# A change to a kernel

A Trainium2 kernel in Tile for eight cores. Each change is traced through the code before it is run; then its result is given, and at the end why.

## The inputs

From the reference program:

~~~python
D_MODEL = 1024
BATCH = 1
SEQ = 256
DEPTH = 2
N_HEADS = 16
HEAD_DIM = D_MODEL // N_HEADS
D_FF = 4 * D_MODEL
N_MIXERS = 2
N_A_LAYERS = (DEPTH + 1) // 2
N_B_LAYERS = DEPTH // 2
NUM_BUCKETS = 32
MAX_DISTANCE = 128
MOBA_BLOCK = 256
MOBA_TOPK = 3
MOBA_Q_CHUNK = 64
DSA_Q_LORA = 256
DSA_KV_LORA = 256
IDX_HEADS = 8
IDX_DIM = 64
DSA_TOPK_MAX = 256
DSA_Q_CHUNK = 128
DSA_IN_DIM = DSA_Q_LORA + DSA_KV_LORA + IDX_DIM + IDX_HEADS
EPS = 1e-6
NEG = -1e30
kernel_name = "hybrid_moba_dsa_decoder"
_drawn_inputs = setup_float32
def setup_float32(seed: int = 0) -> dict:
    key = jax.random.key(0)
    ks = jax.random.split(key, 20)
    D, H, Dh = D_MODEL, N_HEADS, HEAD_DIM
    nrm = lambda k, shape, s: jax.random.normal(k, shape, jnp.float32) * s
    gain = lambda k, shape: 1.0 + 0.05 * jax.random.normal(k, shape, jnp.float32)
    return {
        "x": nrm(ks[0], (BATCH, SEQ, D), 1.0),
        "rel_bias": nrm(ks[1], (NUM_BUCKETS, H), 0.2),
        "ln_attn": gain(ks[2], (DEPTH, D)),
        "ln_mlp": gain(ks[3], (DEPTH, D)),
        "moba_w_qkv": nrm(ks[4], (N_A_LAYERS, D, 3 * D), D ** -0.5),
        "moba_w_o": nrm(ks[5], (N_A_LAYERS, D, D), D ** -0.5),
        "dsa_w_in": nrm(ks[6], (N_B_LAYERS, D, DSA_IN_DIM), D ** -0.5),
        "dsa_g_q": gain(ks[7], (N_B_LAYERS, DSA_Q_LORA)),
        "dsa_g_kv": gain(ks[8], (N_B_LAYERS, DSA_KV_LORA)),
        "dsa_w_uq": nrm(ks[9], (N_B_LAYERS, DSA_Q_LORA, H * Dh), DSA_Q_LORA ** -0.5),
        "dsa_w_qi": nrm(ks[10], (N_B_LAYERS, DSA_Q_LORA, IDX_HEADS * IDX_DIM), DSA_Q_LORA ** -0.5),
        "dsa_w_uk": nrm(ks[11], (N_B_LAYERS, H, Dh, DSA_KV_LORA), DSA_KV_LORA ** -0.5),
        "dsa_w_uv": nrm(ks[12], (N_B_LAYERS, H, DSA_KV_LORA, Dh), DSA_KV_LORA ** -0.5),
        "dsa_w_o": nrm(ks[13], (N_B_LAYERS, H * Dh, D), (H * Dh) ** -0.5),
        "mlp_w_up": nrm(ks[14], (DEPTH, D, D_FF), D ** -0.5),
        "mlp_w_down": nrm(ks[15], (DEPTH, D_FF, D), 0.5 * D_FF ** -0.5),
        "final_norm": gain(ks[16], (D,)),
    }
def setup_float32(seed=0):
    import zlib
    import numpy as np
    out = dict(_drawn_inputs(seed))
    spreads = {}
    factors = {'dsa_g_kv': 3.604}
    for name, (base, spread) in spreads.items():
        noise = np.random.default_rng([zlib.crc32(name.encode()), seed]).standard_normal(out[name].shape)
        drawn = base * np.exp(spread * noise) if base else spread * noise
        out[name] = __import__('jax').numpy.asarray(drawn.astype(out[name].dtype))
    for name, factor in factors.items():
        out[name] = (out[name] * factor).astype(out[name].dtype)
    return out
def setup_inputs():
    return {k: jnp.asarray(v).astype(jnp.bfloat16) for k, v in setup_float32(0).items()}
~~~

## The kernel

This version passes the check below. Parts that the changes do not touch are left out, as marked.

~~~python
import math
import ml_dtypes
import numpy as np
import concourse.bass as bass
from concourse import mybir
BF = mybir.dt.bfloat16
F32 = mybir.dt.float32
A = mybir.AluOpType
AF = mybir.ActivationFunctionType
AX = mybir.AxisListType.X
ALL8 = ("core_a", "core_b", "hbm")
G = [list(range(8))]
NEG = -1e30
EPS = 1e-6
def input_shard_spec():
    return {
        "moba_w_o": (None, None, ALL8),
        "mlp_w_up": (None, None, ALL8),
        "mlp_w_down": (None, ALL8, None),
    }
def _consts():
    eye = np.eye(128, dtype=np.float32)
    j128 = eye[::-1]
    j1 = np.zeros((128, 128), np.float32)
    for half in range(2):
# ... lines 26 to 29 left out
    rep[:32] = np.tile(np.eye(32, dtype=np.float32), (1, 4))
# ... lines 31 to 50 left out
def kernel(tc, ins, outs):
    nc = tc.nc
    E = mybir.EngineType
    with tc.manual_schedule(engines={E.PE, E.Activation, E.DVE}):
        _kernel(tc, nc, ins, outs[0])
def _kernel(tc, nc, ins, out):
# ... lines 57 to 62 left out
    tdram = nc.dram_tensor("bias_scratch", [16, 512], BF)
    tdram2 = nc.dram_tensor("bias_own", [2, 384], BF)
    mm = nc.tensor.matmul
    V, S, PL = nc.vector, nc.scalar, nc.gpsimd
    H2 = range(2)
    with tc.sbuf_pool(name="sb", bufs=1) as pool, tc.sbuf_pool(name="wk", bufs=2) as wk, \
            tc.psum_pool(name="ps", bufs=7) as pp:
        def ps(shape=(128, 512), dt=F32):
            return pp.tile(list(shape), dt, name="ps", tag="ps")
        def T(shape, dt, name, tag=None):
            return pool.tile(list(shape), dt, name=name, tag=tag or name)
        def W(shape, dt, name, bufs=2):
            return wk.tile(list(shape), dt, name=name, tag=name, bufs=bufs)
        def after(load, gate):
            tc.add_manual_dep(
                load.ins, gate.ins.name,
                mybir.DependencyInfo(mybir.DependencyClass.Sync, mybir.DependencyReason.DATA), reason="load order")
        def sync_load(o, i, gate=None):
            d_ = nc.sync.dma_start(out=o, in_=i)
            if gate is not None:
                after(d_, gate)
        zb = T([128, 512], BF, "zb")
        V.memset(zb[:], 0.0)
        pdum = pp.tile([128, 512], F32, name="pdum", tag="pdum", bufs=1)
        def keep_warm(n):
            for _ in range(n):
                mm(pdum[:], zb[:, 0:128], zb[:], start=True, stop=True)
        warm = T([128, 2], F32, "warm")
        V.memset(warm[:], 0.0)
        S.activation(warm[:, 1:2], warm[:, 0:1], AF.Exp)
        xt = [T([128, 1024], BF, f"xt{t}") for t in H2]
        sync_load(xt[0][:], x[0, 0:128, :])
        eyes = T([128, 256], BF, "eyes")
        sync_load(eyes[:], eyes_d[:])
        ident, j128 = eyes[:, 0:128], eyes[:, 128:256]
        rb = T([33, 16], BF, "rb")
        V.memset(rb[32:33], 1.0)
        nc.scalar.dma_start(out=rb[0:32], in_=ins["rel_bias"][:, :])
        oh = T([33, 512], BF, "oh")
        nc.scalar.dma_start(out=oh[:], in_=oh_d[:])
        gl = T([42, 128], BF, "gl")
        nc.scalar.dma_start(out=gl[0:16], in_=ins["ln_attn"][:, :].rearrange("l (k p) -> (l k) p", p=128))
        sync_load(xt[1][:], x[0, 128:256, :])
        pid = nc.sync.partition_id()
        pidv = nc.vector.partition_id()
        wqkv = [T([128, 8, 128], BF, f"wqkv{b}") for b in range(3)]
        def load_qkv(b, gate=None):
            sync_load(wqkv[b][:], ins["moba_w_qkv"][0][:, bass.ds(pid * 128 + b * 1024, 128)]
                      .rearrange("(k p) c -> p k c", p=128), gate)
        onesf = T([128, 128], F32, "onesf")
        V.memset(onesf[:], 1.0)
        mhalf = T([128, 2], F32, "mhalf")
        V.memset(mhalf[:], -0.5)
        epst = T([128, 1], F32, "epst")
        V.memset(epst[:], EPS)
        identf = T([128, 128], F32, "identf")
        V.tensor_copy(identf[:], ident)
        def rsqrt(dst, src):
            n, w = src.shape
            PL.tensor_tensor(dst, src, mhalf[0:n, 0:w], op=A.pow)
        rs = T([128, 2], F32, "rs")
        ss = T([128, 4], F32, "ss")
        pgl, ptb = ps([128, 42], BF), ps([2, 384])
        xp = [[ps([128, 8 // n, 128], BF) for _ in range(n)] for n in (4, 2)]
        gT = T([128, 42], F32, "gT")
        def transpose_x(t):
            for k in range(8):
                nc.tensor.transpose(xp[t][k % len(xp[t])][:, k // len(xp[t])], xt[t][:, k * 128:(k + 1) * 128], ident)
        def square_x(t):
            junk = W([128, 1024], BF, "junk", 1)
            S.activation(junk[:], xt[t][:], AF.Square, accum_out=ss[:, t:t + 1])
        def mean_x(t):
            V.tensor_scalar(ss[:, 2 + t:3 + t], ss[:, t:t + 1], 1.0 / 1024, EPS, op0=A.mult, op1=A.add)
            rsqrt(rs[:, t:t + 1], ss[:, 2 + t:3 + t])
        xT = [[(T([128, 128], BF, f"xh{t}{k}"), T([128, 128], BF, f"xl{t}{k}")) for k in range(8)] for t in H2]
        def split_hi(t, k):
            S.activation(xT[t][k][0][:], xp[t][k % len(xp[t])][:, k // len(xp[t])], AF.Copy, scale=gT[:, k:k + 1])
        def split_lo(t, k):
            V.scalar_tensor_tensor(xT[t][k][1][:], xp[t][k % len(xp[t])][:, k // len(xp[t])], gT[:, k:k + 1], xT[t][k][0][:],
                                   op0=A.mult, op1=A.subtract)
        QT, KT, Vv = [None] * 2, [None] * 2, [None] * 2
        rbc, rd = [None] * 2, [None] * 2
        def row_scale_v(t):
            rd[t] = W([128, 128], F32, "rd")
            V.tensor_scalar(rd[t][:], identf[:], rs[:, t:t + 1], None, op0=A.mult)
        prow = [None] * 2
        def row_scale_mm(t):
            mm(prow[t][:], onesf[:], rd[t][:], start=True, stop=True)
        def row_scale_copy(t):
            rbc[t] = T([128, 128], F32, f"rbc{t}")
            S.copy(rbc[t][:], prow[t][:])
        def project(b, t):
            p = ps([128, 128])
            for k in range(8):
                for e in H2:
                    if b < 2:
                        mm(p[:], wqkv[b][:, k], xT[t][k][e][:], start=k + e == 0, stop=k + e == 8)
                    else:
                        mm(p[:], xT[t][k][e][:], wqkv[2][:, k], start=k + e == 0, stop=k + e == 8)
            return p
        def finish(b, t, p):
            v = T([128, 128], F32, f"qkv{b}{t}")
            if b == 0:
                V.scalar_tensor_tensor(v[:], p[:], 0.125, rbc[t][:], op0=A.mult, op1=A.mult)
                QT[t] = v
            elif b == 1:
                V.tensor_tensor(v[:], p[:], rbc[t][:], op=A.mult)
                KT[t] = v
            else:
                S.activation(v[:], p[:], AF.Copy, scale=rs[:, t:t + 1])
                Vv[t] = v
# ... lines 174 to 190 left out
        def sm_max(t, h, pS):
            nk = 128 * (t + 1)
            V.reduce_max(nms[t][:, h:h + 1], pS[h][:, :nk], axis=AX, negate=True)
        def sm_exp(t, h, pS):
            nk = 128 * (t + 1)
            S.activation(Ps[t][h][:, :nk], pS[h][:, :nk], AF.Exp, bias=nms[t][:, h:h + 1],
                         accum_out=nms[t][:, 2 + h:3 + h])
        def sm_norm(t, h):
            nk = 128 * (t + 1)
            V.reciprocal(nms[t][:, 4 + h:5 + h], nms[t][:, 2 + h:3 + h])
            V.tensor_scalar(Ps[t][h][:, :nk], Ps[t][h][:, :nk], nms[t][:, 4 + h:5 + h], None, op0=A.mult)
        def transpose_p(t):
            for h in H2:
                p = ps([128, 2, 128])
                for kt in range(t + 1):
                    nc.tensor.transpose(p[:, kt], Ps[t][h][:, kt * 128:(kt + 1) * 128], identf[:])
                if h:
                    S.copy(PTs[t][:, h, :t + 1], p[:, :t + 1])
                else:
                    V.tensor_copy(PTs[t][:, h, :t + 1], p[:, :t + 1])
        oTa = []
        def attend(t):
            po = ps([128, 128])
            for h in H2:
                hs = slice(h * 64, h * 64 + 64)
                for kt in range(t + 1):
                    mm(po[hs], Vv[kt][:, hs], PTs[t][:, h, kt], start=kt == 0, stop=kt == t)
            oT = T([128, 2, 128], BF, f"oT{t}")
            S.copy(oT[:, 0], po[:])
            V.tensor_tensor(oT[:, 1], po[:], oT[:, 0], op=A.subtract)
            oa = T([128, 8, 2, 128], BF, f"oTa{t}")
            with tc.collective(replica_groups=G, shared_outs=[oa[:]], sems=1, stream=f"half{t}") as cc:
                inc = cc.remote_dma_broadcast_einops(oa[:], oT[:], remote_sem=cc.sems[0],
                                                     repeat="R p e f -> S p R e f")
                cc.wait_inc(cc.sems[0], inc, acquire=[oa[:]])
            oTa.append(oa)
        keep_warm(3)
        square_x(0)
        transpose_x(0)
        load_qkv(0)
        load_qkv(1)
        rb2 = T([33, 2], BF, "rb2")
        V.tensor_copy(rb2[:], rb[:, bass.ds(pidv * 2, 2)])
        mm(ptb[:], rb2[:], oh[:, 0:384], start=True, stop=True)
        nc.tensor.transpose(pgl[:, 0:16], gl[0:16], ident[0:16, 0:16])
        mean_x(0)
        V.tensor_copy(gT[:, 0:16], pgl[:, 0:16])
        tb2 = T([2, 384], BF, "tb2")
        tcopy = V.tensor_copy(tb2[:], ptb[:])
        nc.sync.dma_start(out=tdram2[:, :], in_=tb2[:])
        transpose_x(1)
        load_qkv(2, tcopy)
        for h in H2:
            s_ = tdram2[h:h + 1, 0:256].copy()
            s_ = bass.AP(tensor=s_.tensor, offset=s_.offset, ap=[[1, 128], [1, 256]])
            nc.sync.dma_start(out=strip[:, h], in_=s_)
        xo = T([128, 2, 128], BF, "xo")
        sync_load(xo[:], x[0][:, bass.ds(pid * 128, 128)].rearrange("(t p) c -> p t c", p=128), tcopy)
        wo1 = T([128, 8, 128], BF, "wo1")
        sync_load(wo1[:], ins["moba_w_o"][0].rearrange("(k p) c -> p k c", p=128), tcopy)
        sync_load(gl[16:32], ins["ln_mlp"][:, :].rearrange("l (k p) -> (l k) p", p=128), tcopy)
        sync_load(gl[32:40], ins["final_norm"][:].rearrange("(k p) -> k p", p=128), tcopy)
        sync_load(gl[40:42], ins["dsa_g_q"][0].rearrange("(k p) -> k p", p=128), tcopy)
        wup = [T([128, 8, 512], BF, f"wup{l}") for l in H2]
        wdn = [T([128, 4, 1024], BF, f"wdn{l}") for l in H2]
        def load_up(l, gate):
            for k in range(4):
                sync_load(wup[l][:, 2 * k:2 * k + 2], ins["mlp_w_up"][l][256 * k:256 * (k + 1), :]
                          .rearrange("(k p) c -> p k c", p=128), gate)
        def load_down(l, gate, js=range(4)):
            for j in js:
                sync_load(wdn[l][:, j], ins["mlp_w_down"][l][128 * j:128 * (j + 1), :], gate)
# ... lines 263 to 265 left out
            split_lo(0, k)
            if k == 1:
                row_scale_v(0)
                row_scale_mm(0)
            if k == 5:
                row_scale_copy(0)
        keep_warm(2)
        p = project(0, 0)
        square_x(1)
        finish(0, 0, p)
        split_hi(1, 0)
        split_hi(1, 1)
        split_lo(1, 0)
# ... lines 279 to 288 left out
        pS, _ = scores(0)
# ... lines 290 to 322 left out
            sm_max(1, h, pS)
            sm_exp(1, h, pS)
        load_up(0, tcopy)
        load_down(0, tcopy, (0, 1))
        load_down(0, s1_mm, (2, 3))
        sm_norm(1, 0)
        sm_norm(1, 1)
        def split_x(src, gcol, i, t):
            xs = T([128, 2, 128], BF, f"xs{i}{t}")
            S.activation(xs[:, 0], src, AF.Copy, scale=gcol)
            V.scalar_tensor_tensor(xs[:, 1], src, gcol, xs[:, 0], op0=A.mult, op1=A.subtract)
            return xs
        def gather_x(xs, i, t):
            xa = T([128, 8, 2, 128], BF, f"xa{i}{t}")
            with tc.collective(replica_groups=G, shared_outs=[xa[:]], sems=1, stream=f"half{t}") as cc:
                inc = cc.remote_dma_broadcast_einops(xa[:], xs[:], remote_sem=cc.sems[0], repeat="R p e f -> S p R e f")
                cc.wait_inc(cc.sems[0], inc, acquire=[xa[:]])
            return xa
        def sum_x(xT_, i, t):
            sq = W([128, 128], F32, "sq")
            S.activation(sq[:], xT_, AF.Square)
            p = ps([1, 128])
            mm(p[:], onesf[:, 0:1], sq[:], start=True, stop=True)
            s1 = T([1, 128], F32, f"s1{i}{t}")
            S.copy(s1[:], p[:])
            s8 = T([8, 128], F32, f"s8{i}{t}")
            so = [s8[:]]
            xw = None
            if i:
                xw = T([128, 8, 16], F32, f"xw{t}")
                so.append(xw[:])
            with tc.collective(replica_groups=G, shared_outs=so, sems=len(so), stream=f"sums{t}") as cc:
                inc2 = cc.remote_dma_broadcast_einops(s8[:], s1[:], remote_sem=cc.sems[0], repeat="R p f -> S (R p) f")
                if i:
                    inc3 = cc.remote_dma_broadcast_einops(
                        xw[:], xT_.rearrange("p (s t) -> p s t", s=8), remote_sem=cc.sems[1],
                        rearrange="R p S t -> S p R t")
                cc.wait_inc(cc.sems[0], inc2, acquire=[s8[:]])
                if i:
                    cc.wait_inc(cc.sems[1], inc3, acquire=[xw[:]])
            return s8, xw
        x1a, s81 = [None] * 2, [None] * 2
        pa = [T([128, 9, 128], F32, f"pa{t}") for t in H2]
        def out_proj(t):
            p = ps([128, 128])
            mm(p[:], xo[:, t], ident, start=True, stop=False)
            for k in range(8):
                for e in H2:
                    mm(p[:], wo1[:, k], oTa[t][:, k, e], start=False, stop=k + e == 8)
            xs = split_x(p[:], gown[:, 0:1], 0, t)
            V.tensor_copy(pa[t][:, 8], p[:])
            x1a[t] = gather_x(xs, 0, t)
        out_proj(0)
        transpose_p(1)
        attend(1)
        s81[0], _ = sum_x(pa[0][:, 8], 0, 0)
        keep_warm(3)
        hT = []
        r2bc = []
        def up0(t, j2):
            p = ps([128, 2, 128])
            for j in H2:
                for k in range(8):
                    for e in H2:
                        c0 = (2 * j2 + j) * 128
                        last = mm(p[:, j], wup[0][:, k, c0:c0 + 128], x1a[t][:, k, e],
                                  start=k + e == 0, stop=k + e == 8)
            js = slice(2 * j2, 2 * j2 + 2)
            hh = hT[t]
            r = W([128, 2, 128], F32, "r")
            S.activation(r[:], p[:], AF.Relu)
            S.activation(hh[:, js, 0], r[:], AF.Square)
            r2 = W([128, 2, 128], F32, "r2")
            V.tensor_tensor(r2[:], r[:], r[:], op=A.mult)
            V.tensor_tensor(hh[:, js, 1], r2[:], hh[:, js, 0], op=A.subtract)
            return last
        def norm2(t):
            p = ps([128, 128])
            mm(p[:], onesf[0:8, :], s81[t][:], start=True, stop=True)
            v = T([128, 128], F32, f"r2bc{t}")
            V.tensor_scalar(v[:], p[:], 1.0 / 1024, EPS, op0=A.mult, op1=A.add)
            V.reciprocal(v[:], v[:])
            r2bc.append(v)
        for t in H2:
            hT.append(T([128, 4, 2, 128], BF, f"hT{t}"))
        gate1a = up0(0, 0)
        out_proj(1)
        x3p = T([128, 2, 2, 8, 64], BF, "x3p", tag="oTa0")
        V.memset(x3p[:].rearrange("p e t m n -> p (e t m n)"), 0.0)
        gate1 = up0(0, 1)
        s81[1], _ = sum_x(pa[1][:, 8], 0, 1)
        win = T([128, 8, 584], BF, "win")
        for k in range(4):
            sync_load(win[:, 2 * k:2 * k + 2], ins["dsa_w_in"][0][256 * k:256 * (k + 1), :]
                      .rearrange("(k p) c -> p k c", p=128), gate1)
        cp = T([128, 576], BF, "cp")
        j1, rep, blk = cp[:, 0:128], cp[0:32, 128:256], cp[0:64, 256:320]
# ... lines 420 to 426 left out
        gk = T([128, 2], BF, "gk")
        sync_load(gk[:], ins["dsa_g_kv"][0].rearrange("(p b) -> p b", b=2), gate1)
        wuq = T([128, 2, 1024], BF, "wuq")
        for c in H2:
            sync_load(wuq[:, c], ins["dsa_w_uq"][0][128 * c:128 * (c + 1), :], gate1)
        wuk = T([128, 8, 256], BF, "wuk")
        for c in H2:
            sync_load(wuk[:, 4 * c:4 * c + 4], ins["dsa_w_uk"][0][8 * c:8 * c + 8]
                      .rearrange("(j a) d c -> (a d) j c", a=2), gate1)
        norm2(0)
        up0(1, 0)
        p = ps([16, 512])
        mm(p[:], rb[:], oh[:], start=True, stop=True)
        tb = T([16, 512], BF, "tb")
        V.tensor_copy(tb[:], p[:])
        nc.sync.dma_start(out=tdram[:, :], in_=tb[:])
        b1 = T([128, 4, 256], BF, "b1")
        for half in H2:
            for g in range(4):
                s_ = tdram[4 * g:4 * g + 1, bass.ds(240 - 128 * half - pid * 16, 256)].copy()
                s_ = bass.AP(tensor=s_.tensor, offset=s_.offset, ap=[[512, 4], [1, 16], [1, 256]])
                nc.sync.dma_start(out=b1[half * 64:(half + 1) * 64, g], in_=s_)
        up0(1, 1)
        norm2(1)
        def down0(t, n):
            p = ps([128, 2, 128])
            for m2 in H2:
                m = 2 * n + m2
                for j in range(4):
                    for e in H2:
                        last = mm(p[:, m2], wdn[0][:, j, m * 128:(m + 1) * 128], hT[t][:, j, e],
                                  start=j + e == 0, stop=j + e == 4)
            V.tensor_tensor(prs[t][:, 2 * n:2 * n + 2], p[:],
                            r2bc[t][:].unsqueeze(1).broadcast_to((128, 2, 128)), op=A.mult)
            return last
        def exchange0(t):
            q = pa[t]
            with tc.collective(replica_groups=G, shared_outs=[q[:, 0:8]], sems=1, stream=f"half{t}") as cc:
                inc = cc.remote_dma_broadcast_einops(q[:, 0:8], prs[t][:], remote_sem=cc.sems[0],
                                                     rearrange="R p S f -> S p R f")
                cc.wait_inc(cc.sems[0], inc, acquire=[q[:, 0:8]])
        prs = [T([128, 8, 128], F32, f"pr{t}") for t in H2]
        for n in range(4):
            down0(0, n)
        exchange0(0)
        x2T = [T([128, 128], F32, f"x2T{t}") for t in H2]
        def reduce2(t, a_, b_):
            V.tensor_reduce(x2T[t][:, a_:b_], pa[t][:, :, a_:b_].rearrange("p r f -> p f r"), axis=AX, op=A.add)
        down0(1, 0)
# ... lines 476 to 486 left out
        gk8 = T([128, 2], F32, "gk8")
# ... lines 488 to 490 left out
        for a_ in H2:
# ... lines 492 to 496 left out
        kiT, kd, pss, ckv = [None] * 2, [None] * 2, [None] * 2, [None] * 2
        ckvT = T([128, 2, 256], BF, "ckvT")
        def key_index(t):
            p = ps([128, 128])
            key_index_mm(t, p, range(8))
            key_index_fin(t, p)
        def key_index_mm(t, p, ks):
            for k in ks:
                for e in H2:
                    g_ = mm(p[:], wki[:, k].rearrange("p a d -> p (a d)"), x2a[t][:, k, e],
                            start=k + e == 0, stop=k + e == 8)
            return g_
        def key_index_fin(t, p):
            v = T([128, 128], F32, f"kiT{t}")
            S.copy(v[:], p[:])
            kiT[t] = v
        def key_norm(t):
            p = ps([128, 1])
            mm(p[:], s82[t][:], onesf[0:8, 0:1], start=True, stop=True)
            r = T([128, 4], F32, f"rk{t}")
            V.tensor_scalar(r[:, 0:1], p[:], 1.0 / 1024, EPS, op0=A.mult, op1=A.add)
            rsqrt(r[:, 1:2], r[:, 0:1])
            pss[t] = r
        def key_diag(t):
            d = T([128, 128], F32, f"kd{t}")
            V.tensor_scalar(d[:], identf[:], pss[t][:, 1:2], None, op0=A.mult)
            kd[t] = d
        def inv_norm(dst, ssq, mx, tmp):
            PL.tensor_scalar(tmp[0], ssq, 1.0 / 256, None, op0=A.mult)
            PL.tensor_scalar(tmp[1], mx, EPS, None, op0=A.mult)
            PL.tensor_tensor(tmp[0], tmp[0], tmp[1], op=A.add)
            rsqrt(dst, tmp[0])
        def latent_mm(t):
            p = ps([128, 256])
            for k in range(8):
                mm(p[:], x2a[t][:, k, 0], win[:, k, 256:512], start=k == 0, stop=k == 7)
            return p
        def latent_sq(t, p):
            sq = W([128, 256], F32, "sqk", 1)
            a = T([128, 4], F32, f"sk{t}")
            S.activation(sq[:], p[:], AF.Square, accum_out=a[:, 0:1])
            inv_norm(a[:, 3:4], a[:, 0:1], pss[t][:, 0:1], (a[:, 1:2], a[:, 2:3]))
            return a
        def latent_fin(t, p, a):
            v = T([128, 256], BF, f"ckv{t}")
            S.activation(v[:], p[:], AF.Copy, scale=a[:, 3:4])
            ckv[t] = v
        def latent_t(t):
            p = ps([128, 2, 128], BF)
            for c in H2:
                nc.tensor.transpose(p[:, c], ckv[t][:, c::2], ident)
            S.copy(ckvT[:, :, t * 128:(t + 1) * 128], p[:])
        x2o = T([128, 8, 2, 32], BF, "x2o")
        s8o = T([8, 32], F32, "s8o")
        def own(t):
            V.tensor_copy(x2o[:, :, :, t * 16:(t + 1) * 16], x2a[t][:, :, :, bass.ds(pidv * 16, 16)])
        for h in H2:
            reduce2(1, 64 * h, 64 * h + 64)
        x2a[1] = gather_x(split_x(x2T[1][:], gown[:, 1:2], 1, 1), 1, 1)
        own(0)
        key_index(0)
        pk0 = latent_mm(0)
        s82[1], xw[1] = sum_x(x2T[1][:], 1, 1)
        key_norm(0)
        a0 = latent_sq(0, pk0)
        V.tensor_copy(s8o[:, 0:16], s82[0][:, bass.ds(pidv * 16, 16)])
        keep_warm(8)
        own(1)
        key_diag(0)
        pq = []
        for c in H2:
            p = ps([128, 32])
            for k in range(8):
                for e in H2:
                    mm(p[:], win[:, k, c * 128:(c + 1) * 128], x2o[:, k, e], start=k + e == 0, stop=k + e == 8)
            pq.append(p)
        cqT = T([128, 2, 2, 32], BF, "cqT")
        for c in H2:
# ... lines 575 to 619 left out
        for t in H2:
# ... lines 621 to 625 left out
            s_ = T([128, 32], F32, f"scT{t}")
            V.tensor_reduce(s_[:], rl[:].rearrange("p a (j q) -> p q (a j)", q=32), axis=AX, op=A.add)
            s4 = T([128, 4, 32], F32, f"scR{t}")
            V.tensor_copy(s4[:], s_[:].unsqueeze(1).broadcast_to((128, 4, 32)))
            scT.append(s4)
        key_diag(1)
        pct = ps([32, 256])
        for k in range(4):
            mm(pct[:], x2o[:, k, 0], win[:, k, 0:256], start=k == 0, stop=False, skip_group_check=True)
        for t in H2:
            mm(psc[:, t * 128:(t + 1) * 128], scT[t][:].rearrange("p r q -> p (r q)"), kd[t][:],
               start=False, stop=t == 1, skip_group_check=True)
        for k in range(4, 8):
            mm(pct[:], x2o[:, k, 0], win[:, k, 0:256], start=False, stop=k == 7, skip_group_check=True)
        pmx = ps([32, 1])
        mm(pmx[:], s8o[:], onesf[0:8, 0:1], start=True, stop=True)
        sw = [T([128, 256], F32, "sw0"), T([128, 256], F32, "sw1")]
        m8 = T([128, 8, 8], F32, "m8")
        cur = psc
        for i in range(8):
            V.max(m8[:, i], cur[:])
            V.match_replace(sw[i % 2][:], m8[:, i], cur[:], -3e38)
            cur = sw[i % 2]
        unsel = T([128, 256], BF, "unsel")
        V.tensor_scalar(unsel[:], cur[:], -2e38, -NEG, op0=A.is_gt, op1=A.mult)
        sqc = T([32, 256], F32, "sqc")
        a = T([32, 8], F32, "sq_")
        S.activation(sqc[:], pct[:], AF.Square, accum_out=a[:, 0:1])
        S.activation(a[:, 1:2], pmx[:], AF.Copy, scale=1.0 / 1024, bias=EPS)
        inv_norm(a[:, 4:5], a[:, 0:1], a[:, 1:2], (a[:, 2:3], a[:, 3:4]))
        latent_fin(0, pk0, a0)
        x2w = T([128, 8, 32], F32, "x2w")
        for t in H2:
            S.copy(x2w[:, :, t * 16:(t + 1) * 16], xw[t][:])
        pk1 = latent_mm(1)
        cqn = T([32, 256], BF, "cqn")
        S.activation(cqn[:], pct[:], AF.Copy, scale=a[:, 4:5])
        a1 = latent_sq(1, pk1)
        latent_t(0)
# ... lines 665 to 677 left out
        latent_fin(1, pk1, a1)
        keep_warm(2)
        qlT = T([128, 2, 8, 2, 32], BF, "qlT", tag="wqkv1")
        for a_ in H2:
            p = ps([128, 2, 8, 32])
            for c in H2:
                for j in range(8):
                    mm(p[:, c, j], wuk[a_ * 64:(a_ + 1) * 64, j, c::2],
                       qnT[a_ * 64:(a_ + 1) * 64, j], start=True, stop=True)
            for c in H2:
                S.activation(qlT[:, c, :, a_], p[:, c], AF.Copy, scale=gk8[:, c:c + 1])
        keep_warm(4)
        latent_t(1)
        qlTf = qlT[:].rearrange("p c j a q -> p c (j a q)")
        p3 = []
        for mh in H2:
            p = ps([128, 4, 32])
            mm(p[:].rearrange("p m t -> p (m t)"), identf[:], x2w[:, 4 * mh:4 * mh + 4].rearrange("p m t -> p (m t)"),
               start=True, stop=False, skip_group_check=True)
            p3.append(p)
        pl, Pg = [], []
# ... lines 699 to 706 left out
        for g in range(4):
            L = W([128, 256], F32, "L", 4)
            V.tensor_tensor_reduce(out=L[:], in0=pl[g][:], in1=unsel[:], scale=1.0, scalar=3e38,
                                   op0=A.add, op1=A.min, accum_out=nm[:, g:g + 1])
            P = W([128, 256], BF, "Pb", 4)
# ... lines 712 to 715 left out
        o2T = T([128, 8, 32], BF, "o2T")
        def norm_p(g):
            V.reciprocal(nm[:, 8 + g:9 + g], nm[:, 4 + g:5 + g])
            V.tensor_scalar(Pg[g][:], Pg[g][:], nm[:, 8 + g:9 + g], None, op0=A.mult)
        def trans_p(g):
            pt = ps([128, 2, 128], BF)
            for t in H2:
                nc.tensor.transpose(pt[:, t], Pg[g][:, t * 128:(t + 1) * 128], ident)
            if g % 2:
                V.tensor_copy(P2T[:, :, g], pt[:])
            else:
                S.copy(P2T[:, :, g], pt[:])
        def mix(gp):
            fs = slice(gp * 256, gp * 256 + 256)
            for c in H2:
                p = ps([128, 256])
                for t in H2:
                    mm(p[:], ckv[t][:, c::2], P2T[:, t].rearrange("p g r -> p (g r)")[:, fs],
                       start=t == 0, stop=t == 1)
                if c:
                    S.activation(olT[:, c, fs], p[:], AF.Copy, scale=gkf[:, c:c + 1])
                else:
                    V.tensor_scalar(olT[:, c, fs], p[:], gkf[:, c:c + 1], None, op0=A.mult)
        def heads(gp):
            p = ps([128, 4, 32])
            for h in range(8 * gp, 8 * gp + 8):
                a_, j = h % 2, h // 2
                for c in H2:
                    mm(p[a_ * 64:(a_ + 1) * 64, j - 4 * gp], wuv[:, h, c], olT[:, c, h * 32:(h + 1) * 32],
                       start=c == 0, stop=c == 1)
            V.tensor_copy(o2T[:, 4 * gp:4 * gp + 4], p[:])
        def project2(kh, mh):
            for m in range(4):
                for k in range(4 * kh, 4 * kh + 4):
                    mm(p3[mh][:, m], wo2[:, k, (4 * mh + m) * 128:(4 * mh + m + 1) * 128], o2T[:, k],
                       start=False, stop=kh == 1 and k == 7, skip_group_check=True)
        norm_p(0)
        trans_p(0)
        norm_p(1)
        trans_p(1)
        norm_p(2)
        mix(0)
        norm_p(3)
        trans_p(2)
        trans_p(3)
        heads(0)
        mix(1)
        project2(0, 0)
        project2(0, 1)
        heads(1)
        project2(1, 0)
        x3a = []
        x3q = x3p[:].rearrange("p e t m (i c) -> p e t m i c", c=4)
        sq = T([128, 8, 32], F32, "tsq")
        def send_x3(mh):
            x3s = T([128, 4, 32], BF, f"x3s{mh}")
            V.tensor_tensor(x3s[:], p3[mh][:],
                            gT[:, 24 + 4 * mh:28 + 4 * mh].unsqueeze(2).broadcast_to((128, 4, 32)), op=A.mult)
            xa = T([128, 8, 4, 32], BF, f"x3a{mh}", tag=f"xa0{mh}")
            with tc.collective(replica_groups=G, shared_outs=[xa[:]], sems=1, stream=f"half{mh}") as cc:
                inc = cc.remote_dma_broadcast_einops(xa[:], x3s[:], remote_sem=cc.sems[0],
                                                     repeat="R p e f -> S p R e f")
                cc.wait_inc(cc.sems[0], inc, acquire=[xa[:]])
            x3a.append(xa)
        def spread_x3(mh):
            S.activation(sq[:, 4 * mh:4 * mh + 4], p3[mh][:], AF.Square)
            for c in (2 * mh, 2 * mh + 1):
                m0 = 2 * (c % 2)
                src = p3[mh][:, m0:m0 + 2].rearrange("p m (t i) -> p t m i", t=2)
                S.copy(x3q[:, 0, :, 2 * c:2 * c + 2, :, c], src)
                V.tensor_tensor(x3q[:, 1, :, 2 * c:2 * c + 2, :, c], src, x3q[:, 0, :, 2 * c:2 * c + 2, :, c],
                                op=A.subtract)
        p4 = [ps([64, 256]) for _ in H2]
        def residual(t):
            for m in range(8):
                for e in H2:
                    mm(p4[t][:, (m % 2) * 128:(m % 2 + 1) * 128], x3p[:, e, t, m], ident,
                       start=m + e == 0, stop=False, skip_group_check=True)
        send_x3(0)
        project2(1, 1)
        send_x3(1)
        for mh in H2:
# ... lines 798 to 800 left out
        r3g = T([128, 2], F32, "r3g")
        def norm3():
            sr = T([128, 32], F32, "tsr")
            V.tensor_reduce(sr[:], sq[:].rearrange("p m t -> p t m"), axis=AX, op=A.add)
            p = ps([16, 2])
            for t in H2:
                mm(p[:, t:t + 1], sr[:, t * 16:(t + 1) * 16], onesf[:, 0:1], start=True, stop=True)
            r3 = T([16, 2], F32, "r3")
            V.tensor_scalar(r3[:], p[:], 1.0 / 1024, EPS, op0=A.mult, op1=A.add)
            V.reciprocal(r3[:], r3[:])
            with tc.collective(replica_groups=G, shared_outs=[r3g[:]], sems=1, stream="norm") as cc:
                inc = cc.remote_dma_broadcast_einops(r3g[:], r3[:], remote_sem=cc.sems[0], repeat="R p f -> S (R p) f")
                cc.wait_inc(cc.sems[0], inc, acquire=[r3g[:]])
        h1 = T([128, 4, 256], BF, "h1", tag="hT0")
        pj = [ps([128, 256]) for _ in range(4)]
        for mh in H2:
            if mh:
                norm3()
            for j in range(4):
                for k in range(4):
                    mm(pj[j][:], wup[1][:, 4 * mh + k, j * 128:(j + 1) * 128],
                       x3a[mh][:, :, k].rearrange("p r (t i) -> p t r i", t=2),
                       start=mh + k == 0, stop=mh + k == 4)
        for j in range(4):
            r = W([128, 256], F32, "r")
            S.activation(r[:], pj[j][:], AF.Relu)
            V.tensor_tensor(h1[:, j], r[:], r[:], op=A.mult)
        residual(0)
        blkf = T([64, 64], F32, "blkf")
        V.tensor_copy(blkf[:], blk)
        pa1 = []
        for t in H2:
            pr1 = T([128, 1024], BF, f"pr1{t}", tag=f"pr{t}")
            for nh in H2:
                pq_ = [ps([128, 256]), ps([128, 256])]
                for n2 in H2:
                    for j in range(4):
                        c0 = nh * 512 + n2 * 256
                        mm(pq_[n2][:], h1[:, j, t * 128:(t + 1) * 128], wdn[1][:, j, c0:c0 + 256],
                           start=j == 0, stop=j == 3)
                S.activation(pr1[:, nh * 512:nh * 512 + 256], pq_[0][:], AF.Copy, scale=r3g[:, t:t + 1])
                V.tensor_scalar(pr1[:, nh * 512 + 256:nh * 512 + 512], pq_[1][:], r3g[:, t:t + 1], None, op0=A.mult)
            q = T([128, 1024], BF, f"pa1{t}", tag=f"xt{t}")
            with tc.collective(replica_groups=G, shared_outs=[q[:]], sems=1, stream=f"half{t}") as cc:
                inc = cc.remote_dma_broadcast_einops(q[:], pr1[:], remote_sem=cc.sems[0],
                                                     rearrange="R (S q) f -> S (R q) f")
                cc.wait_inc(cc.sems[0], inc, acquire=[q[:]])
            pa1.append(q)
        residual(1)
        for t in H2:
            for c in range(4):
                mm(p4[t][:], sel[:, c], pa1[t][:, c * 256:(c + 1) * 256], start=False, stop=c == 3,
                   skip_group_check=True)
            sq4 = T([64, 256], F32, f"sq4{t}")
            r4 = T([64, 4], F32, f"r4{t}")
            S.activation(sq4[:], p4[t][:], AF.Square, accum_out=r4[:, 0:1])
            p = ps([64, 1])
            mm(p[:], blkf[:], r4[:, 0:1], start=True, stop=True)
# ... lines 859 to 863 left out
            with tc.collective(replica_groups=G, shared_outs=[ya[:]], sems=1, stream=f"half{t}") as cc:
                inc = cc.remote_dma_broadcast_einops(ya[:], yt[:], remote_sem=cc.sems[0], repeat="R p f -> S p R f")
                cc.wait_inc(cc.sems[0], inc, acquire=[ya[:]])
            eng = nc.scalar if t else nc.sync
            eng.dma_start(out=out[0][t * 128:(t + 1) * 128, :]
                          .rearrange("(r i) (c f) -> (i c) r f", r=8, c=4), in_=ya[:])
~~~

## The check

Each version is built for the chip and then run in the instruction-level simulator with its race detector on. The run must end, and the outputs must be finite and agree with the reference within bounds. A version can fail by a data race, a semaphore race, a deadlock, NaN or inf, wrong values, a read of memory that it has not written, or a refusal by the build. The simulator fills memory that was never written with NaN and refuses most reads of bytes that still belong to an earlier tile. Tile gives a tile its slot at its first write; tiles of one tag take their slots in the order in which the code first writes them, while other ready work may be reordered; a deadlock over slots is found when the kernel is built. The race detector takes semaphore waits and drains, with what follows from them, as order. Queue order serves between TensorE's matmuls and transposes, except in the row-tile case below; on another engine it does not order a compute instruction's write after an earlier compute instruction's read, whatever the distance. It also counts as data races, when nothing orders them, two engines on one PSUM bank and 32-partition quadrant, reads included; two matmuls from different row tiles of one tiling mode into one bank and quadrant; and two Pool instructions in which different Q7 cores both read or both write the same 16 partitions, the cores being counted from each operand's start partition. A wait on an engine's compute instruction covers its earlier compute instructions. Most reads of SBUF or PSUM bytes last written under another tensor's name are refused, padding included.

## Change 1, to the kernel above

~~~diff
--- before.py
+++ after.py
@@ -98,10 +98,10 @@
         rb = T([33, 16], BF, "rb")
         V.memset(rb[32:33], 1.0)
         nc.scalar.dma_start(out=rb[0:32], in_=ins["rel_bias"][:, :])
+        gl = T([42, 128], BF, "gl")
+        nc.scalar.dma_start(out=gl[0:16], in_=ins["ln_attn"][:, :].rearrange("l (k p) -> (l k) p", p=128))
         oh = T([33, 512], BF, "oh")
         nc.scalar.dma_start(out=oh[:], in_=oh_d[:])
-        gl = T([42, 128], BF, "gl")
-        nc.scalar.dma_start(out=gl[0:16], in_=ins["ln_attn"][:, :].rearrange("l (k p) -> (l k) p", p=128))
         sync_load(xt[1][:], x[0, 128:256, :])
         pid = nc.sync.partition_id()
         pidv = nc.vector.partition_id()
@@ -130,9 +130,9 @@
                 nc.tensor.transpose(xp[t][k % len(xp[t])][:, k // len(xp[t])], xt[t][:, k * 128:(k + 1) * 128], ident)
         def square_x(t):
             junk = W([128, 1024], BF, "junk", 1)
-            S.activation(junk[:], xt[t][:], AF.Square, accum_out=ss[:, t:t + 1])
+            S.activation(junk[:], xt[t][:], AF.Square, scale=1.0 / 32, accum_out=ss[:, t:t + 1])
         def mean_x(t):
-            V.tensor_scalar(ss[:, 2 + t:3 + t], ss[:, t:t + 1], 1.0 / 1024, EPS, op0=A.mult, op1=A.add)
+            PL.tensor_scalar(ss[:, 2 + t:3 + t], ss[:, t:t + 1], EPS, None, op0=A.add)
             rsqrt(rs[:, t:t + 1], ss[:, 2 + t:3 + t])
         xT = [[(T([128, 128], BF, f"xh{t}{k}"), T([128, 128], BF, f"xl{t}{k}")) for k in range(8)] for t in H2]
         def split_hi(t, k):
@@ -224,21 +224,22 @@
                                                      repeat="R p e f -> S p R e f")
                 cc.wait_inc(cc.sems[0], inc, acquire=[oa[:]])
             oTa.append(oa)
-        keep_warm(3)
+        keep_warm(5)
         square_x(0)
         transpose_x(0)
         load_qkv(0)
         load_qkv(1)
         rb2 = T([33, 2], BF, "rb2")
         V.tensor_copy(rb2[:], rb[:, bass.ds(pidv * 2, 2)])
+        nc.tensor.transpose(pgl[:, 0:16], gl[0:16], ident[0:16, 0:16])
         mm(ptb[:], rb2[:], oh[:, 0:384], start=True, stop=True)
-        nc.tensor.transpose(pgl[:, 0:16], gl[0:16], ident[0:16, 0:16])
+        V.tensor_copy(gT[:, 0:16], pgl[:, 0:16])
         mean_x(0)
-        V.tensor_copy(gT[:, 0:16], pgl[:, 0:16])
         tb2 = T([2, 384], BF, "tb2")
         tcopy = V.tensor_copy(tb2[:], ptb[:])
         nc.sync.dma_start(out=tdram2[:, :], in_=tb2[:])
         transpose_x(1)
+        keep_warm(2)
         load_qkv(2, tcopy)
         for h in H2:
             s_ = tdram2[h:h + 1, 0:256].copy()
@@ -269,7 +270,6 @@
                 row_scale_mm(0)
             if k == 5:
                 row_scale_copy(0)
-        keep_warm(2)
         p = project(0, 0)
         square_x(1)
         finish(0, 0, p)
@@ -326,7 +326,6 @@
         load_down(0, tcopy, (0, 1))
         load_down(0, s1_mm, (2, 3))
         sm_norm(1, 0)
-        sm_norm(1, 1)
         def split_x(src, gcol, i, t):
             xs = T([128, 2, 128], BF, f"xs{i}{t}")
             S.activation(xs[:, 0], src, AF.Copy, scale=gcol)
@@ -370,13 +369,15 @@
                 for e in H2:
                     mm(p[:], wo1[:, k], oTa[t][:, k, e], start=False, stop=k + e == 8)
             xs = split_x(p[:], gown[:, 0:1], 0, t)
+            if t == 0:
+                sm_norm(1, 1)
             V.tensor_copy(pa[t][:, 8], p[:])
             x1a[t] = gather_x(xs, 0, t)
         out_proj(0)
         transpose_p(1)
         attend(1)
+        keep_warm(3)
         s81[0], _ = sum_x(pa[0][:, 8], 0, 0)
-        keep_warm(3)
         hT = []
         r2bc = []
         def up0(t, j2):
@@ -410,7 +411,6 @@
         x3p = T([128, 2, 2, 8, 64], BF, "x3p", tag="oTa0")
         V.memset(x3p[:].rearrange("p e t m n -> p (e t m n)"), 0.0)
         gate1 = up0(0, 1)
-        s81[1], _ = sum_x(pa[1][:, 8], 0, 1)
         win = T([128, 8, 584], BF, "win")
         for k in range(4):
             sync_load(win[:, 2 * k:2 * k + 2], ins["dsa_w_in"][0][256 * k:256 * (k + 1), :]
@@ -434,7 +434,6 @@
             sync_load(wuk[:, 4 * c:4 * c + 4], ins["dsa_w_uk"][0][8 * c:8 * c + 8]
                       .rearrange("(j a) d c -> (a d) j c", a=2), gate1)
         norm2(0)
-        up0(1, 0)
         p = ps([16, 512])
         mm(p[:], rb[:], oh[:], start=True, stop=True)
         tb = T([16, 512], BF, "tb")
@@ -446,6 +445,8 @@
                 s_ = tdram[4 * g:4 * g + 1, bass.ds(240 - 128 * half - pid * 16, 256)].copy()
                 s_ = bass.AP(tensor=s_.tensor, offset=s_.offset, ap=[[512, 4], [1, 16], [1, 256]])
                 nc.sync.dma_start(out=b1[half * 64:(half + 1) * 64, g], in_=s_)
+        up0(1, 0)
+        s81[1], _ = sum_x(pa[1][:, 8], 0, 1)
         up0(1, 1)
         norm2(1)
         def down0(t, n):
@@ -516,16 +517,15 @@
             r = T([128, 4], F32, f"rk{t}")
             V.tensor_scalar(r[:, 0:1], p[:], 1.0 / 1024, EPS, op0=A.mult, op1=A.add)
             rsqrt(r[:, 1:2], r[:, 0:1])
+            PL.tensor_scalar(r[:, 2:3], r[:, 0:1], EPS, None, op0=A.mult)
             pss[t] = r
         def key_diag(t):
             d = T([128, 128], F32, f"kd{t}")
-            V.tensor_scalar(d[:], identf[:], pss[t][:, 1:2], None, op0=A.mult)
+            S.activation(d[:], identf[:], AF.Copy, scale=pss[t][:, 1:2])
             kd[t] = d
-        def inv_norm(dst, ssq, mx, tmp):
-            PL.tensor_scalar(tmp[0], ssq, 1.0 / 256, None, op0=A.mult)
-            PL.tensor_scalar(tmp[1], mx, EPS, None, op0=A.mult)
-            PL.tensor_tensor(tmp[0], tmp[0], tmp[1], op=A.add)
-            rsqrt(dst, tmp[0])
+        def inv_norm(dst, msq, emx):
+            PL.tensor_tensor(msq, msq, emx, op=A.add)
+            rsqrt(dst, msq)
         def latent_mm(t):
             p = ps([128, 256])
             for k in range(8):
@@ -534,8 +534,8 @@
         def latent_sq(t, p):
             sq = W([128, 256], F32, "sqk", 1)
             a = T([128, 4], F32, f"sk{t}")
-            S.activation(sq[:], p[:], AF.Square, accum_out=a[:, 0:1])
-            inv_norm(a[:, 3:4], a[:, 0:1], pss[t][:, 0:1], (a[:, 1:2], a[:, 2:3]))
+            S.activation(sq[:], p[:], AF.Square, scale=1.0 / 16, accum_out=a[:, 0:1])
+            inv_norm(a[:, 3:4], a[:, 0:1], pss[t][:, 2:3])
             return a
         def latent_fin(t, p, a):
             v = T([128, 256], BF, f"ckv{t}")
@@ -545,7 +545,8 @@
             p = ps([128, 2, 128], BF)
             for c in H2:
                 nc.tensor.transpose(p[:, c], ckv[t][:, c::2], ident)
-            S.copy(ckvT[:, :, t * 128:(t + 1) * 128], p[:])
+            for c in H2:
+                S.activation(ckvT[:, c, t * 128:(t + 1) * 128], p[:, c], AF.Copy, scale=gk8[:, c:c + 1])
         x2o = T([128, 8, 2, 32], BF, "x2o")
         s8o = T([8, 32], F32, "s8o")
         def own(t):
@@ -560,7 +561,7 @@
         key_norm(0)
         a0 = latent_sq(0, pk0)
         V.tensor_copy(s8o[:, 0:16], s82[0][:, bass.ds(pidv * 16, 16)])
-        keep_warm(8)
+        keep_warm(2)
         own(1)
         key_diag(0)
         pq = []
@@ -629,6 +630,8 @@
             V.tensor_copy(s4[:], s_[:].unsqueeze(1).broadcast_to((128, 4, 32)))
             scT.append(s4)
         key_diag(1)
+        pmx = ps([32, 1])
+        mm(pmx[:], s8o[:], onesf[0:8, 0:1], start=True, stop=True)
         pct = ps([32, 256])
         for k in range(4):
             mm(pct[:], x2o[:, k, 0], win[:, k, 0:256], start=k == 0, stop=False, skip_group_check=True)
@@ -637,8 +640,6 @@
                start=False, stop=t == 1, skip_group_check=True)
         for k in range(4, 8):
             mm(pct[:], x2o[:, k, 0], win[:, k, 0:256], start=False, stop=k == 7, skip_group_check=True)
-        pmx = ps([32, 1])
-        mm(pmx[:], s8o[:], onesf[0:8, 0:1], start=True, stop=True)
         sw = [T([128, 256], F32, "sw0"), T([128, 256], F32, "sw1")]
         m8 = T([128, 8, 8], F32, "m8")
         cur = psc
@@ -650,9 +651,9 @@
         V.tensor_scalar(unsel[:], cur[:], -2e38, -NEG, op0=A.is_gt, op1=A.mult)
         sqc = T([32, 256], F32, "sqc")
         a = T([32, 8], F32, "sq_")
-        S.activation(sqc[:], pct[:], AF.Square, accum_out=a[:, 0:1])
-        S.activation(a[:, 1:2], pmx[:], AF.Copy, scale=1.0 / 1024, bias=EPS)
-        inv_norm(a[:, 4:5], a[:, 0:1], a[:, 1:2], (a[:, 2:3], a[:, 3:4]))
+        S.activation(a[:, 1:2], pmx[:], AF.Copy, scale=EPS / 1024, bias=EPS * EPS)
+        S.activation(sqc[:], pct[:], AF.Square, scale=1.0 / 16, accum_out=a[:, 0:1])
+        inv_norm(a[:, 4:5], a[:, 0:1], a[:, 1:2])
         latent_fin(0, pk0, a0)
         x2w = T([128, 8, 32], F32, "x2w")
         for t in H2:
@@ -684,8 +685,7 @@
                 for j in range(8):
                     mm(p[:, c, j], wuk[a_ * 64:(a_ + 1) * 64, j, c::2],
                        qnT[a_ * 64:(a_ + 1) * 64, j], start=True, stop=True)
-            for c in H2:
-                S.activation(qlT[:, c, :, a_], p[:, c], AF.Copy, scale=gk8[:, c:c + 1])
+            S.copy(qlT[:, :, :, a_], p[:])
         keep_warm(4)
         latent_t(1)
         qlTf = qlT[:].rearrange("p c j a q -> p c (j a q)")
@@ -721,7 +721,7 @@
             pt = ps([128, 2, 128], BF)
             for t in H2:
                 nc.tensor.transpose(pt[:, t], Pg[g][:, t * 128:(t + 1) * 128], ident)
-            if g % 2:
+            if g == 3:
                 V.tensor_copy(P2T[:, :, g], pt[:])
             else:
                 S.copy(P2T[:, :, g], pt[:])
@@ -749,20 +749,15 @@
                 for k in range(4 * kh, 4 * kh + 4):
                     mm(p3[mh][:, m], wo2[:, k, (4 * mh + m) * 128:(4 * mh + m + 1) * 128], o2T[:, k],
                        start=False, stop=kh == 1 and k == 7, skip_group_check=True)
-        norm_p(0)
-        trans_p(0)
-        norm_p(1)
-        trans_p(1)
-        norm_p(2)
+        for g in range(4):
+            norm_p(g)
+            trans_p(g)
         mix(0)
-        norm_p(3)
-        trans_p(2)
-        trans_p(3)
+        mix(1)
         heads(0)
-        mix(1)
+        heads(1)
         project2(0, 0)
         project2(0, 1)
-        heads(1)
         project2(1, 0)
         x3a = []
         x3q = x3p[:].rearrange("p e t m (i c) -> p e t m i c", c=4)
@@ -785,7 +780,6 @@
                 S.copy(x3q[:, 0, :, 2 * c:2 * c + 2, :, c], src)
                 V.tensor_tensor(x3q[:, 1, :, 2 * c:2 * c + 2, :, c], src, x3q[:, 0, :, 2 * c:2 * c + 2, :, c],
                                 op=A.subtract)
-        p4 = [ps([64, 256]) for _ in H2]
         def residual(t):
             for m in range(8):
                 for e in H2:
@@ -811,41 +805,50 @@
             with tc.collective(replica_groups=G, shared_outs=[r3g[:]], sems=1, stream="norm") as cc:
                 inc = cc.remote_dma_broadcast_einops(r3g[:], r3[:], remote_sem=cc.sems[0], repeat="R p f -> S (R p) f")
                 cc.wait_inc(cc.sems[0], inc, acquire=[r3g[:]])
-        h1 = T([128, 4, 256], BF, "h1", tag="hT0")
-        pj = [ps([128, 256]) for _ in range(4)]
-        for mh in H2:
-            if mh:
-                norm3()
-            for j in range(4):
-                for k in range(4):
-                    mm(pj[j][:], wup[1][:, 4 * mh + k, j * 128:(j + 1) * 128],
-                       x3a[mh][:, :, k].rearrange("p r (t i) -> p t r i", t=2),
-                       start=mh + k == 0, stop=mh + k == 4)
-        for j in range(4):
-            r = W([128, 256], F32, "r")
-            S.activation(r[:], pj[j][:], AF.Relu)
-            V.tensor_tensor(h1[:, j], r[:], r[:], op=A.mult)
-        residual(0)
+        h1 = T([128, 4, 2, 128], BF, "h1", tag="hT0")
+        for t in H2:
+            pj = [ps([128, 2, 128]) for _ in H2]
+            for mh in H2:
+                if t and mh == 0:
+                    norm3()
+                for j in range(4):
+                    for k in range(4):
+                        mm(pj[j // 2][:, j % 2].rearrange("p (r i) -> p r i", r=8),
+                           wup[1][:, 4 * mh + k, j * 128:(j + 1) * 128],
+                           x3a[mh][:, :, k, t * 16:(t + 1) * 16],
+                           start=mh + k + j % 2 == 0, stop=mh + k == 4, skip_group_check=True)
+            for j2 in H2:
+                r = W([128, 2, 128], F32, "r")
+                S.activation(r[:], pj[j2][:], AF.Relu)
+                V.tensor_tensor(h1[:, 2 * j2:2 * j2 + 2, t], r[:], r[:], op=A.mult)
         blkf = T([64, 64], F32, "blkf")
         V.tensor_copy(blkf[:], blk)
-        pa1 = []
+        pa1 = [T([128, 1024], BF, f"pa1{t}", tag=f"xt{t}") for t in H2]
+        def exchange1(t, nh, fs):
+            q = pa1[t]
+            with tc.collective(replica_groups=G, shared_outs=[q[:, fs]], sems=1, stream=f"half{(t + nh) % 2}") as cc:
+                inc = cc.remote_dma_broadcast_einops(q[:, fs], pr1s[t][:, fs], remote_sem=cc.sems[0],
+                                                     rearrange="R (S q) f -> S (R q) f")
+                cc.wait_inc(cc.sems[0], inc, acquire=[q[:, fs]])
+        pr1s = []
         for t in H2:
             pr1 = T([128, 1024], BF, f"pr1{t}", tag=f"pr{t}")
+            pr1s.append(pr1)
             for nh in H2:
                 pq_ = [ps([128, 256]), ps([128, 256])]
                 for n2 in H2:
                     for j in range(4):
                         c0 = nh * 512 + n2 * 256
-                        mm(pq_[n2][:], h1[:, j, t * 128:(t + 1) * 128], wdn[1][:, j, c0:c0 + 256],
+                        mm(pq_[n2][:], h1[:, j, t], wdn[1][:, j, c0:c0 + 256],
                            start=j == 0, stop=j == 3)
                 S.activation(pr1[:, nh * 512:nh * 512 + 256], pq_[0][:], AF.Copy, scale=r3g[:, t:t + 1])
                 V.tensor_scalar(pr1[:, nh * 512 + 256:nh * 512 + 512], pq_[1][:], r3g[:, t:t + 1], None, op0=A.mult)
-            q = T([128, 1024], BF, f"pa1{t}", tag=f"xt{t}")
-            with tc.collective(replica_groups=G, shared_outs=[q[:]], sems=1, stream=f"half{t}") as cc:
-                inc = cc.remote_dma_broadcast_einops(q[:], pr1[:], remote_sem=cc.sems[0],
-                                                     rearrange="R (S q) f -> S (R q) f")
-                cc.wait_inc(cc.sems[0], inc, acquire=[q[:]])
-            pa1.append(q)
+                if t:
+                    exchange1(t, nh, slice(nh * 512, nh * 512 + 512))
+            if not t:
+                exchange1(t, 0, slice(0, 1024))
+        p4 = [ps([64, 256]) for _ in H2]
+        residual(0)
         residual(1)
         for t in H2:
             for c in range(4):
~~~

### Trace

1. The diff, in order.
 - The `gl` load moves ahead of `oh` on the scalar queue.
 - `square_x` takes `scale=1.0/32`; `mean_x` adds EPS on Pool into `ss`.
 - Warm-up counts change (`pdum` only). The `pgl` transpose moves up, ahead of `ptb`, and the `gT` copy moves up, ahead of `mean_x(0)`.
 - `sm_norm(1, 1)` moves into `out_proj(0)`.
 - `sum_x(..., 0, 1)` and `up0(1, 0)` move later.
 - `key_norm` writes `r[:, 2:3]`; `key_diag` moves to ScalarE; `inv_norm` works in place.
 - `gk8` scaling moves from `qlT` to `ckvT`.
 - `pmx` is written before `pct`; its scale and bias change.
 - `trans_p` chooses other engines; `mix` and `heads` are reordered.
 - The second MLP is split by `t`, two groups per bank in `pj`; `h1` becomes `[128,4,2,128]`.
 - The last exchange for `t=1` is split in halves; `p4` and `residual` come later.

2. Opening PSUM slots, tag `ps`, seven. `transpose_x(0)` takes 4 (k%4), `pgl` the fifth, `ptb` the sixth, `xp[1][0]` the seventh; `xp[1][1]` is the eighth and must wait. Can it be freed? `tcopy` is the last reader of `ptb`. VectorE ahead of it has memsets, the `identf` copy, `rb2` and the `gT` copy, which need only loads, earlier VectorE work and the `pgl` transpose, the last ahead of `transpose_x(1)` on TensorE. `mean_x` no longer stands on VectorE there. So the slot frees and no cycle exists. `pgl[:, 0:16]` is written before `gT` reads it; `gl[0:16]` is loaded.

3. Mean of squares. (x/32)² = x²/1024, so `ss[:, t]` is the mean, and Pool adds EPS. The operands are SBUF F32 `[128,1]` columns, legal for Pool, which has no PSUM path. Could two Pool instructions race? The Trainium skill warns that Q7 cores are not mutually ordered, but both instructions start at partition 0, so core k touches its own sixteen partitions, and Tile follows the `ss` dependence.

4. `sm_norm(1, 1)`. It needs `nms[1]` and `Ps[1][1]` from `sm_exp(1, 1)`, written earlier. It stands on VectorE after the `xs` subtraction, which waits for `out_proj(0)` matmuls and the half-0 gather. Does that gather need anything from `Ps[1]`? `oTa[0]` came from `attend(0)`; no. `transpose_p(1)` follows `out_proj(0)`, so its reads see normalised values.

5. `s81[1]`. Its first printed reader is `norm2(1)`, after `up0(1, 1)`; the call now stands just before that. `pa[1][:, 8]` is written by `out_proj(1)`, earlier. `up0(1, 0)` needs `x1a[1]` and `hT[1]`, both made earlier. `sum_x`'s bank is freed by its own `S.copy`.

6. `inv_norm`. Query side: sum of (p/16)² is ssq/256; `a[:, 1]` = EPS·pmx/1024 + EPS² = EPS·(mean + EPS). The old value was EPS·(pmx/1024 + EPS). Equal. Key side: `r[:, 2]` = EPS·`r[:, 0]`, same. Column 2 of `[128,4]` exists and is written before `pss[t] = r` is used. The in-place `msq` is elementwise on identical addresses. 1e-12 is normal in fp32.

7. `key_diag` on ScalarE: `identf` from SBUF, scale a `[128,1]` F32 pointer written by Pool. Legal, and Tile orders Pool to ScalarE. Does ScalarE stall on itself? `key_norm` needs a matmul, VectorE and Pool only, with `s82[t]` sent earlier. Closed.

8. `gk8`. The old product summed `qlT[p,c]·gk8[p,c]` against `ckvT[p,c]`; moving the factor to the other side of the same contraction index (p, c) leaves scores equal up to bf16 rounding. The `mix` reads `ckv`, not `ckvT`. Some readers of `ckvT` fall in omitted lines; nothing printed uses it otherwise. `gk8` is created before `latent_t(0)`. `S.copy(qlT[:, :, :, a_], p[:])`: both are (128,2,8,32), three free dimensions, the same count as the `x3q` copies; for a_=0 and 1 all 1024 columns get written.

9. `pmx` earlier: it reads `s8o` whole. Columns 0:16 come from a printed copy; 16:32 are written in omitted lines, so this access cannot be closed from print. The move passes only `key_diag(1)`, `pct` and `psc` matmuls, none of which writes `s8o`, so the writer's place relative to it is unchanged. The live set of banks is also unchanged.

10. Attention tail. `trans_p(0..2)` drain on ScalarE, g=3 on VectorE after `norm_p(3)`. `mix(0)` needs fs 0:256 over all rows of `P2T` for g 0,1; `heads(0)` reads `olT` columns 0..255, `heads(1)` 256..511, after `mix(1)`. Two `p3` banks persist; the rest rotate through five. `project2(0, ·)` uses k 0..3 from `heads(0)`, `(1, 0)` k 4..7.

11. Shared banks in `pj`. For `pj[0]`: j=0, mh=0, k=0 starts, clearing the bank bits; its k=1..3 accumulate in columns 0..127. j=1, k=0 has start False; columns 128..255 have clear bits, so it overwrites, as the Trainium skill states for disjoint columns in one bank. mh=1 adds to both; no second start. j=2 and j=3 repeat it in `pj[1]`. Output (8,16) matches `x3a[mh][:, :, k, t*16:(t+1)*16]`. Column r·16+i equals the old order per `t`.

12. Slots there: `p3` two, `pj` two for t=0, norm's `p` one, `pj` two for t=1: seven at most. `norm3` needs `sq` from `spread_x3`, before the relus on ScalarE. Its VectorE work follows the t=0 multiplies, which wait only on finished t=0 matmuls. `h1` fills `[:, 0:2, t]`, then `[:, 2:4, t]`: all four j. It has 2048 bytes per partition, as `hT0`; `r` has 1024, as before.

13. Split exchange. t=0 sends 0:1024 on `half0`; t=1 sends 0:512 on `half1`, 512:1024 on `half0`. All of `pa1[1]` is filled before `sel` reads c=0..3; each send follows its two writers. `pr1s[t]` is appended before the call. Could two collectives on `half0` confuse semaphores? Each opens its own `cc.sems[0]` with its own wait, and the second is no longer data-dependent on the first. How the builder shares semaphores per stream is not printed; no printed line shows a shared increment.

14. `p4` first written after all `pq_` drains: two banks, plus `p` for the norm. `x3p` was filled by `spread_x3`; m=0,e=0 starts, m=1 writes the other half's columns on clear bits. No cycle.

15. No fault follows from the printed lines. The riskiest new access is the odd-j matmul without start in `pj`, closed by `start=mh + k + j % 2 == 0` preceding it in the same bank. The residual risk is the back-to-back use of stream `half0`. The forecast is a pass.

Verdict before the run: it passes the check (chance of passing: 75 in 100).

### Result

The version passed the check.

## Why change 1 passed

A near version read memory that it had not written, or went out of bounds:

~~~text
concourse.bass_interp.WorkerFailure: Worker process crashed during simulation: 5 (exit code 1), 6 (exit code 1), 7 (exit code 1), 8 (exit code 1)
Worker 5 raised RuntimeError: Attempt to read data for psum tensor ps_1514 (id: 90) accessed memory that's potentially conflicting with
- ps_1673 (line 71, id: 99)
(The other workers' errors are in this exception's `raised`, and on stderr.)
~~~

From that version to this one:

~~~diff
--- before.py
+++ after.py
@@ -781,5 +781,4 @@
                 V.tensor_tensor(x3q[:, 1, :, 2 * c:2 * c + 2, :, c], src, x3q[:, 0, :, 2 * c:2 * c + 2, :, c],
                                 op=A.subtract)
-        p4 = [ps([64, 256]) for _ in H2]
         def residual(t):
             for m in range(8):
@@ -849,4 +848,6 @@
             if not t:
                 exchange1(t, 0, slice(0, 1024))
+        p4 = [ps([64, 256]) for _ in H2]
+        residual(0)
         residual(1)
         for t in H2:
~~~

The version passes. Its weakest place is the accumulation into `p4`: the `sel` matmuls run with `start=False`, so an earlier matmul must have opened the bank for each `t`. `residual(0)` and `residual(1)` do that. Their m=0, e=0 matmul has `start=m + e == 0`; m=1 then overwrites columns 128 to 255, whose bits that start cleared.

The near version differs by the place of `p4 = [...]` and by having no `residual(0)` call at all. There the first write of `p4[0]` is a `sel` matmul with `start=False`, which reads bytes that still belong to an earlier tile. The message reports this: a read for `ps_1514` (id 90) conflicting with `ps_1673` (id 99). These are likely `p4[0]`, made before `pj`, and a later `pq_` tile; the message names neither. Moving the `p4` line alone likely changes nothing, since a slot is given at first write (not run).

The deciding rule is the message's refusal of another tile's bytes. The Trainium skill's PSUM page gives the chip's side: a matmul without `first_mm` adds where an earlier matmul left the bit set. Stale sums would enter `p4[0]`, and its residual would be missing (not run on a chip).

The trace in hindsight. The forecast was right. Step 14 bears on it: it finds the start at m=0, e=0 and the clear bits for m=1. It does not name the `sel` matmuls that rely on that start, nor say that dropping one call would leave a bank unopened.

Step 9, "The move passes only `key_diag(1)`, `pct` and `psc` matmuls": `key_diag(1)` precedes `pmx` both before and after; only the `pct` and `psc` matmuls are passed. The same step's "The live set of banks is also unchanged" is not exact either: `pmx` now takes its bank before `pct`, so it can hold one during matmuls that used to run before its first write.

Step 12, "which wait only on finished t=0 matmuls": the multiplies read `r`, so they wait on ScalarE's relu.

Step 13, "each send follows its two writers": this holds for the two sends of t=1; the send of t=0 covers 0:1024 and follows four.

Step 14, "`p4` first written after all `pq_` drains": `residual(0)` follows the `pq_` matmuls on TensorE, but it needs only a free slot among the seven, not the drain of every `pq_` tile.

Steps 8 and 9 rest partly on left-out lines (`ckvT` readers, `s8o` columns 16:32), and step 12 on the `spread_x3` call. The pass settles those doubts, and step 13's over stream `half0`, for the checker.

To carry over. When a change moves or removes the matmuls that open a PSUM accumulation, check for every tile in the list that some matmul with `start` true still precedes its first `start=False` matmul.
